# A change to a kernel

A Trainium2 kernel in Tile. Each change is traced through the code before it is run; then its result is given, and at the end why.

## The inputs

From the reference program:

~~~python
D_MODEL = 1024
BATCH = 1
SEQ = 256
DEPTH = 1
N_MEM = 256
EPS = 1e-6
GLA_HEADS = 4
GLA_DK = D_MODEL // 16
GLA_DV = D_MODEL // 8
GLA_RANK = 16
GLA_GATE_NORMALIZER = 16.0
GLA_CHUNK = 64
MOBA_HEADS = 4
MOBA_DH = D_MODEL // 16
MOBA_BLOCK = 256
MOBA_TOPK = 3
MOBA_QBLOCK = 128
MEM_HEADS = 4
MEM_DH = D_MODEL // 16
GLA_QK_W = GLA_HEADS * GLA_DK
GLA_V_W = GLA_HEADS * GLA_DV
MOBA_W = MOBA_HEADS * MOBA_DH
MEM_W = MEM_HEADS * MEM_DH
D_MIX = GLA_V_W + MOBA_W + MEM_W
IN_SPLITS = (GLA_QK_W, GLA_QK_W, GLA_V_W, GLA_V_W, GLA_RANK, MOBA_W, MOBA_W, MOBA_W, MEM_W)
D_IN = sum(IN_SPLITS)
N_GROUPS = 4
EXPERTS_PER_GROUP = 8
N_EXPERTS = N_GROUPS * EXPERTS_PER_GROUP
MOE_TOPK = 2
MOE_FF = D_MODEL // 2
MOE_BLOCK = 128
DEPTH_2 = 2
N_MIXERS = 2
N_ATTN_LAYERS = (DEPTH_2 + 1) // 2
N_SSM_LAYERS = DEPTH_2 // 2
HEAD_DIM = 64
N_HEADS = D_MODEL // (2 * HEAD_DIM)
Q_BLOCK = 128
REL_BUCKETS = 32
REL_MAX_DIST = 128
GROUP_CH = 16
GROUPS = D_MODEL // GROUP_CH
SSM_STATE = 64
def setup_inputs(seed=0):
    out = dict(first_inputs(seed))
    for name, value in second_inputs(seed + 1).items():
        if name != "x":
            out[name + "_2"] = value
    return out
def setup_inputs(seed=0):
    import zlib
    import numpy as np
    out = dict(_drawn_inputs(seed))
    spreads = {}
    factors = {'mem_norm_g': 8.0,
     'gla_out_norm_g': 22.44,
     'moba_q_norm_g': 31.181,
     'moba_k_norm_g': 27.407,
     'mem_q_norm_g': 8.0,
     'mem_k_norm_g': 8.0,
     'b_router_group': 51.615,
     'b_router_expert': 24.718,
     'ssm_lam_re_2': 200.0,
     'ssm_c_re_2': 123.528,
     'ssm_c_im_2': 124.536,
     'ssm_b_glu_2': 64.0,
     'b_gla_gk': 3.259,
     'ffn_norm_g': 7.601,
     'attn_subln_g_2': 43.768,
     'ssm_lam_im_2': 33.328,
     'ssm_log_dt_2': 37.248,
     'ssm_b_re_2': 45.736,
     'ssm_b_im_2': 45.584,
     'norm_g_2': 8.0,
     'attn_lam_2': 8.0,
     'rel_bias_2': 5.897,
     'ple_w_gate_2': 3.753}
    for name, (base, spread) in spreads.items():
        noise = np.random.default_rng([zlib.crc32(name.encode()), seed]).standard_normal(out[name].shape)
        drawn = base * np.exp(spread * noise) if base else spread * noise
        out[name] = jnp.asarray(drawn.astype(out[name].dtype))
    for name, factor in factors.items():
        out[name] = (out[name] * factor).astype(out[name].dtype)
    return out
~~~

## The kernel

This version passes the check below. Parts that the changes do not touch are left out, as marked.

~~~python
import math
from contextlib import nullcontext
import numpy as np
import concourse.bass as bass
from concourse import mybir
F32 = mybir.dt.float32
F32R = mybir.dt.float32r
BF = mybir.dt.bfloat16
I32 = mybir.dt.int32
AF = mybir.ActivationFunctionType
OP = mybir.AluOpType
AX = mybir.AxisListType
P = 128
# ... lines 14 to 16 left out
NE = 32
# ... lines 18 to 36 left out
    same = (q // 64) == (k // 64)
# ... lines 38 to 53 left out
    off, at, parts = {}, 0, []
# ... lines 55 to 61 left out
    off, at, parts = {}, 0, []
# ... lines 63 to 73 left out
def layout(i):
# ... lines 75 to 82 left out
    u1 = [_units(i["w_mem_kv"][0], 4, 512)] + [_units(b, 4, 512) for b in blocks]
# ... lines 84 to 111 left out
    p2 = {"pre": np.stack([_cols(ng[l, n]) for l in range(2) for n in (0, 2, 4, 6)], 1),
# ... lines 113 to 127 left out
    at = []
# ... lines 129 to 150 left out
        for hh in range(2):
# ... lines 152 to 175 left out
class Build:
# ... lines 177 to 180 left out
    def rsqrt(self, s0, n, log, tag, s1=None, half=0):
        V = self.nc.vector
        def T(name, tag_=None, bufs=2):
            return self.sm.tile([P, n], F32, name=name, tag=tag_ or f"{name}{n}", bufs=bufs)
# ... lines 185 to 199 left out
        V.scalar_tensor_tensor(t, t, RS_B, t, op0=OP.add, op1=OP.mult)
        V.scalar_tensor_tensor(w, t, RS_C, w, op0=OP.add, op1=OP.mult)
# ... lines 202 to 206 left out
        V.scalar_tensor_tensor(w, t, 1.5, w, op0=OP.add, op1=OP.mult)
# ... lines 208 to 216 left out
    def load(self, src, pool=None, eng=None, bufs=None):
        t = (pool or self.raw).tile([P, 2048], F32, name="raw", tag="raw", bufs=bufs)
# ... lines 219 to 222 left out
    def split_half(self, raw, h, c, pin=None):
        src = raw[:, h * 1024:h * 1024 + 1024]
# ... lines 225 to 234 left out
    def mm3(self, ps, act, ak, w, wk, c0, c1, first, last, pin=lambda i: i):
        nc = self.nc
        hi, lo = act
        whi, wlo = w[wk]
        pin(nc.tensor.matmul(ps, hi[:, ak, :], whi[:, c0:c1], start=first, stop=False))
        pin(nc.tensor.matmul(ps, hi[:, ak, :], wlo[:, c0:c1], start=False, stop=False))
        pin(nc.tensor.matmul(ps, lo[:, ak, :], whi[:, c0:c1], start=False, stop=last))
# ... lines 242 to 256 left out
        for half in range(2):
# ... lines 258 to 268 left out
    def bcast_row(self, pool, src_row, n, tag, bufs=None, eng=None):
# ... lines 270 to 272 left out
    def pool(self, name, bufs=1, side="left"):
        return self.tc.tile_pool(name=name, bufs=bufs, side=side, reuse_waits="tile")
# ... lines 275 to 278 left out
    def run(self):
        nc, tc, a = self.nc, self.tc, self.a
        from contextlib import ExitStack
        with ExitStack() as es:
# ... lines 283 to 286 left out
            self.ps = es.enter_context(tc.tile_pool(name="ps", bufs=2, space=bass.MemoryType.PSUM))
# ... lines 288 to 319 left out
    def acc(self, name="acc"):
        return self.ps.tile([P, 512], F32, name=name, tag="acc", bufs=4)
    def mmt(self, name="mm"):
        return self.ps.tile([P, 512], F32, name=name, tag="mm", bufs=2)
    def tpt(self, name="tp"):
        return self.ps.tile([P, 512], F32, name=name, tag="tp", bufs=2)
    def block1(self):
        nc, a, b1, sm = self.nc, self.a, self.b1, self.sm
# ... lines 328 to 341 left out
        mT = self.raw.tile([P, 2048], F32, name="raw", tag="raw")
        w0 = self.raw.tile([P, 2048], F32, name="raw", tag="raw")
# ... lines 344 to 400 left out
        def evac(pss, scale, tag, bufs, fn=AF.Copy):
# ... lines 402 to 492 left out
        self.rs = []
# ... lines 494 to 539 left out
    def heads_T(self, hn, c0, g, scale, dst, t):
        nc = self.nc
        pt = self.tpt()
        for pr in range(2):
            nc.tensor.transpose(pt[:, pr * P:(pr + 1) * P], hn[:, c0 + pr * P:c0 + (pr + 1) * P], self.ident)
        nc.vector.tensor_scalar(dst[:, :, t * P:(t + 1) * P], pt[:, 0:256].rearrange("p (a b) -> p a b", a=2),
                                g, scale, op0=OP.mult, op1=OP.mult)
# ... lines 547 to 559 left out
    def attn(self, kind, t, vs, dist):
        nc, b1, sm, V = self.nc, self.b1, self.sm, self.nc.vector
# ... lines 562 to 564 left out
        sp = [self.acc("s").rearrange("p (h k) -> p h k", h=2) for _ in range(2)]
        for pr in range(2):
# ... lines 567 to 574 left out
        for m in range(2):
            src = sp[m][:, :, c]
            if kind == 0:
# ... lines 578 to 581 left out
                src = pm[:, m, :, c]
# ... lines 583 to 589 left out
        for i in range(2):
            pT = self.tpt("pT").rearrange("p (h k) -> p h k", h=2)
# ... lines 592 to 604 left out
        for pr in range(2):
# ... lines 606 to 609 left out
    def gla_prep(self, qk, lrT, wgk, rx):
        nc, b1, sm = self.nc, self.b1, self.sm
# ... lines 612 to 622 left out
        nc.scalar.activation(e, e, AF.Exp, scale=-1.0)
# ... lines 624 to 626 left out
        for t in range(2):
# ... lines 628 to 633 left out
            nc.scalar.activation(self.dec[:, :, 2 * t:2 * t + 2], pd[:, 0:4].rearrange("p (a b) -> p a b", a=2),
                                 AF.Exp, scale=1.0 / 16)
            en = b1.tile([P, 3, 256], F32, name="en", tag="en", bufs=1)
            qd, ki, kd = en[:, 0, :], en[:, 1, :], en[:, 2, :]
            nc.scalar.activation(qd, pc[:, 0:256], AF.Exp, scale=1.0 / 16)
            nc.scalar.activation(ki, pc[:, 0:256], AF.Exp, scale=-1.0 / 16)
            self.exp = nc.scalar.activation(kd, pc[:, 256:512], AF.Exp, scale=1.0 / 16)
# ... lines 641 to 644 left out
            for src, dst in ((qd, self.qdT), (ki, self.kiT)):
                pt = self.tpt()
                for pr in range(2):
                    nc.tensor.transpose(pt[:, pr * P:(pr + 1) * P], src[:, pr * P:(pr + 1) * P], self.ident)
                nc.scalar.activation(dst[:, :, t * P:(t + 1) * P],
                                     pt[:, 0:256].rearrange("p (a b) -> p a b", a=2), AF.Copy)
# ... lines 651 to 654 left out
    def gla_state(self, am, v):
        nc, b1, sm, V = self.nc, self.b1, self.sm, self.nc.vector
        mask = self.C("lt").bitcast(I32).unsqueeze(1).to_broadcast([P, 2, P])
        for t in range(2):
            ts_ = slice(t * P, (t + 1) * P)
            for m in range(2):
                r0 = 64 * m
                pa = self.acc("pa")
# ... lines 663 to 667 left out
        for c in range(3):
            t, c0 = c // 2, 64 * (c % 2)
            pd = self.tpt("pds")
# ... lines 671 to 683 left out
    def gla(self, am, st, v, sil):
        nc, b1, sm, V = self.nc, self.b1, self.sm, self.nc.vector
        for t in range(2):
            pos = [self.mmt("po0"), self.mmt("po1")]
            for pr in range(2):
                for m in range(2):
                    nc.tensor.matmul(pos[m][:, pr * P:(pr + 1) * P], am[t][:, 2 * pr + m, :],
                                     v[t][:, (2 * pr + m) * P:(2 * pr + m + 1) * P], start=True, stop=False,
                                     skip_group_check=True)
                for cc in range(2):
                    for m in range(2):
                        c = 2 * t + (cc + m) % 2
                        r0, q0 = 64 * m, 64 * (c % 2)
                        if c:
                            nc.tensor.matmul(pos[m][q0:q0 + 64, pr * P:(pr + 1) * P],
                                             self.qdT[r0:r0 + 64, pr, c * 64:c * 64 + 64],
                                             st[c - 1][r0:r0 + 64, pr, :], start=False, stop=True,
                                             skip_group_check=True)
# ... lines 702 to 704 left out
            ss = sm.tile([P, 4], F32, name="sso", tag="ssh4", bufs=2)
            V.tensor_reduce(ss, sq.rearrange("p (h d) -> p h d", h=4), AX.X, OP.add)
            rr = self.rsqrt(ss, 4, 7, "rsh4")
            on = b1.tile([P, 512], F32, name="on", tag="tmp", bufs=3)
# ... lines 709 to 712 left out
            pt = self.tpt()
# ... lines 714 to 717 left out
    def moe(self):
        nc, mo = self.nc, self.mo
        tc, L, rs, V = self.tc, self.L, self.rs, self.nc.vector
# ... lines 721 to 724 left out
        def bc(ap, shape):
            return ap.to_broadcast([P] + shape)
# ... lines 727 to 731 left out
        pr = self.mmt("rank")
        tri, one = self.tri, self.one
        for t in range(2):
# ... lines 735 to 745 left out
            V.tensor_tensor(lm.rearrange("p (g e) -> p g e", g=4),
                            L[:, t, 4:36].rearrange("p (g e) -> p g e", g=4),
                            bc(c4.unsqueeze(2), [4, 8]), OP.add)
# ... lines 749 to 761 left out
        s1 = self.C("slot1").unsqueeze(1)
        def one_hot(gr, ts=(0, 1), o=None):
            o = o or mo.tile([P, 2, 4, CAP], F32, name="OH", tag="OH", bufs=1)
            for t in ts:
                V.tensor_tensor(o[:, t], pos[:, t, 4 * gr:4 * gr + 4].unsqueeze(2).to_broadcast([P, 4, CAP]),
                                s1.to_broadcast([P, 4, CAP]), OP.is_equal)
            return o
        OH, pg1 = None, self.tpt("pgx")
        zero = mo.tile([32, 256], BF, name="zero", tag="slk", bufs=2)
        V.memset(zero, 0.0)
        nc.tensor.matmul(pg1[:, 0:8 * CAP], zero[:, 0:P], zero, start=True, stop=False, skip_group_check=True)
        for t in range(2):
# ... lines 774 to 779 left out
            for k in range(8):
                nc.tensor.matmul(pg1[:, k * CAP:(k + 1) * CAP], self.x[t][:, k * P:(k + 1) * P], OH[:, t, 0, :],
                                 start=False, stop=t == 1, skip_group_check=True)
        nc.tensor.matmul(pr[:, 64:96], one, ob[:, 0, :], start=True, stop=False)
        nc.tensor.matmul(pr[:, 64:96], one, ob[:, 1, :], start=False, stop=True)
        def gained(dst, src, k0, n):
            V.tensor_tensor(dst, src.rearrange("p (a b) -> p a b", a=4),
                            self.p1("ffn_g")[:, k0:k0 + 4].unsqueeze(2).to_broadcast([P, 4, n]), OP.mult)
        slots, g = T("slots", [2, 32]), T("g", [2, 2])
        def slot_values():
# ... lines 790 to 796 left out
            psl = self.tpt("psl")
            ss = mo.tile([P, 4, P], F32, name="sl", tag="yhi", bufs=2)
            gs = mo.tile([P, 4, 2, 32], F32, name="gr", tag="yhi", bufs=2)
            for k in range(2):
                for t in range(2):
# ... lines 802 to 808 left out
                    V.tensor_scalar(gr_[:, 1, :], oh[k][:, t, :], rs[t], None, op0=OP.mult)
# ... lines 810 to 814 left out
        def gather(oh_of, n, x):
# ... lines 816 to 818 left out
            for half in range(2):
                c = slice(half * 512, half * 512 + 512)
                pt = self.tpt("pgx")
                for t in range(2):
                    nc.tensor.matmul(pt[:n, :], oh_of(t), x[t][:, c], start=t == 0, stop=t == 1)
                xt.append(mo.tile([P, 512], F32, name="xt", tag="yhi", bufs=2))
                if half == 0:
                    nc.scalar.activation(xt[half][:n, :], pt[:n, :], AF.Copy)
                else:
                    V.tensor_copy(xt[half][:n, :], pt[:n, :])
            for half in range(2):
                pt = self.tpt("pgx")
                for k in range(4):
                    nc.tensor.transpose(pt[:, k * n:(k + 1) * n], xt[half][:n, k * P:(k + 1) * P], self.ident[:n, :n])
                gained(xg[:, 4 * half:4 * half + 4, :], pt[:, 0:4 * n], 4 * half, n)
            return xg
        def expert(units, xg, s0, ohT, cols, acc):
            up = self.mmt("up")
            for k in range(8):
                u = units[k // 2].rearrange("p (k j c) -> p k j c", k=2, j=4)
                for j in range(4):
                    nc.tensor.matmul(up[32 * j:32 * j + 32, 0:256], xg[:, k, s0:s0 + CAP], u[:, k % 2, j, :],
                                     start=k == 0, stop=k == 7, skip_group_check=True)
            rcol, gcol = cols()
            sg = mo.tile([P, P], F32, name="sg", tag="slk", bufs=2)
            nc.scalar.activation(sg, up[:, 0:P], AF.Silu, scale=rcol)
            hid = sg
            V.scalar_tensor_tensor(hid, up[:, P:256], rcol, sg, op0=OP.mult, op1=OP.mult)
            pt = self.tpt("hidT")
# ... lines 848 to 852 left out
            for hh in range(2):
                pd = self.mmt("pd")
                for j in range(4):
                    u = units[4 + j // 2].rearrange("p (k c) -> p k c", k=2)
                    nc.tensor.matmul(pd[32 * j:32 * j + 32, :], hT[:, 32 * j:32 * j + 32],
                                     u[:, j % 2, hh * 512:hh * 512 + 512], start=True, stop=True,
                                     skip_group_check=True)
# ... lines 860 to 862 left out
                ys.append((yhi, ylo))
            for t in range(2):
                for hh in range(2):
                    o, first, last = acc(t, hh)
                    nc.tensor.matmul(o, oT[:, t * P:(t + 1) * P], ys[hh][0], start=first, stop=False)
                    nc.tensor.matmul(o, oT[:, t * P:(t + 1) * P], ys[hh][1], start=False, stop=last)
                    if first and last:
                        xs = self.x[t][:, hh * 512:(hh + 1) * 512]
                        V.tensor_tensor(xs, xs, o, OP.add)
        def main_ohT(e):
            po = self.tpt("ohT")
            for t in range(2):
                nc.tensor.matmul(po[:, t * P:(t + 1) * P], posb[:, t, e:e + 1].to_broadcast([P, P]), self.identb,
# ... lines 876 to 887 left out
        macc = [[self.acc(f"macc{t}{h}") for h in range(2)] for t in range(2)]
# ... lines 889 to 913 left out
        for t in range(2):
            for hh in range(2):
                xs = self.x[t][:, hh * 512:(hh + 1) * 512]
                V.tensor_tensor(xs, xs, macc[t][hh], OP.add)
    def overflow(self, cnt, cmax, pos, oh, g, gather, expert):
        nc, tc, a, mo, V = self.nc, self.tc, self.a, self.mo, self.nc.vector
# ... lines 920 to 930 left out
        for t in range(2):
# ... lines 932 to 934 left out
            V.tensor_copy(Ga[:, t, NE:NE + 1], self.rs[t])
# ... lines 936 to 943 left out
        with tc.For_i(1, rounds, 1) as r:
            V.tensor_scalar(rc, rc, float(CAP), None, op0=OP.add)
            V.memset(ec, -1.0)
            with tc.For_i(0, NE, 1) as e:
                V.tensor_scalar(ec, ec, 1.0, None, op0=OP.add)
                fl = nc.values_load(flat[0:1, bass.ds(r * NE + e, 1)], min_val=0, max_val=1)
                with tc.If(fl > 0):
                    sel = mo.tile([P, NE], F32, name="osel")
                    V.tensor_scalar(sel, self.C("w32"), ec, float(-NE), op0=OP.add, op1=OP.add)
                    V.tensor_scalar(sel, sel, 0.0, None, op0=OP.is_equal)
                    ohr, q = [], mo.tile([P, NE], F32, name="oq")
                    pgs = self.mmt("opgs")
                    po = self.tpt("ooh")
                    for t in range(2):
                        pe = mo.tile([P, 1], F32, name=f"ope{t}")
                        V.tensor_tensor(q, sel, pos[:, t, :], OP.mult)
# ... lines 960 to 965 left out
                        ohr.append(of)
                    gcol = mo.tile([P, 1], F32, name="ogc")
                    rcol = mo.tile([P, 1], F32, name="orc")
                    V.tensor_tensor(q, sel, pgs[:, 0:NE], OP.mult)
# ... lines 970 to 976 left out
                    expert(units, xg, 0, lambda: oT, lambda: (rcol, gcol),
                           lambda t, hh: ((self.mmt if t else self.tpt)("oacc"), True, True))
    att_v, att_qk = (0, 6), (2, 4, 8, 10)
    def block2(self):
        nc, tc, wk = self.nc, self.tc, self.wk
        o2 = self.off["p2"]
        n2 = max(e for _, e in o2.values())
        prm = wk.tile([P, n2], F32, name="prm2")
        nc.gpsimd.dma_start(prm, self.a["p2"])
        def p2(n):
            s, e = o2[n]
            return prm[:, s:e]
        self.p2 = p2
        with self.pool("s5p") as self.sp:
# ... lines 991 to 993 left out
        with self.pool("s5p") as self.sp:
# ... lines 995 to 1001 left out
        with self.pool("pj") as pp:
            self.pj = [[pp.tile([P, 512], F32, name=f"pj{t}{h}") for h in range(2)] for t in range(2)]
# ... lines 1004 to 1007 left out
            self.ple(1, self.pj)
    def gains(self, l, n):
        g = self.p2("pre").rearrange("p (a k) -> p a k", k=8)
# ... lines 1011 to 1014 left out
        return self.wk.tile([P, 512], F32, name="tmp", tag="tmp", bufs=2)
    def add_normed(self, t, halves, grow, half=0, last=False):
# ... lines 1017 to 1024 left out
        r = self.rsqrt(s0, 1, 10, "rsp", s1, half)
# ... lines 1026 to 1032 left out
        if not last:
            self.rs[t] = self.rstd_of(self.x[t], "rsx")
# ... lines 1035 to 1037 left out
    def pre(self, l, n):
        act0, self.act0 = self.act0 or self.to_T(self.x[0], self.gains(l, n)), None
        return [act0, self.to_T(self.x[1], self.gains(l, n))], self.rs[:]
    def ffn(self, f, l, n0, hook=None):
        nc, wk, a = self.nc, self.wk, self.a
        if f == 0:
            act, rs = [], []
            for t in range(2):
                act.append(self.to_T(self.x[t], self.gains(l, n0)))
                with self.tc.issue_after(self.hi.ins):
                    rs.append(self.rstd_of(self.x[t], "rsx"))
        else:
            act, rs = self.pre(l, n0)
        acc = [[self.acc() for _ in range(2)] for _ in range(2)]
        win, wout, hid, pend = {}, {}, {}, []
        def in_(j, t):
            ps = self.mmt()
            for k in range(8):
                self.mm3(ps, act[t], k, win[j][k // 4], k % 4, 0, 512, k == 0, k == 7)
# ... lines 1057 to 1059 left out
            self.act = nc.scalar.activation(sg, ps[:, 0:256], AF.Silu, scale=rs[t])
            h = wk.tile([P, 256], F32, name="hid", tag="hid", bufs=2)
            nc.vector.scalar_tensor_tensor(h, ps[:, 256:512], rs[t], sg, op0=OP.mult, op1=OP.mult)
            pend.append((j, t, h))
        def transposed():
# ... lines 1065 to 1067 left out
            pt = self.tpt()
# ... lines 1069 to 1074 left out
        def out_(j, t):
            if (j, t) not in hid:
                transposed()
            for k in range(2):
                for hh in range(2):
                    self.mm3(acc[t][hh], hid[j, t], k, wout[j], k, hh * 512, hh * 512 + 512,
# ... lines 1081 to 1100 left out
        for j in range(2, NB):
# ... lines 1102 to 1105 left out
            for t in range(2):
                in_(j, t)
                out_(j - 1, t)
                if j == NB - 1:
# ... lines 1110 to 1112 left out
                    self.add_normed(t, acc[t], grow, 1)
            if hook:
                next(hook, None)
    def diff_attn(self):
        nc, wk, a, sm, tc = self.nc, self.wk, self.a, self.sm, self.tc
        V = nc.vector
        act, rs = self.pre(0, 1)
        rq = []
        for t in range(2):
            q = sm.tile([P, 1], F32, name="rq", tag="rq", bufs=2)
            V.tensor_scalar(q, rs[t], 0.125, None, op0=OP.mult)
            rq.append(q)
# ... lines 1125 to 1128 left out
        pr = wk.tile([P, 2, 64], F32, name="lampr")
# ... lines 1130 to 1138 left out
        nc.vector.tensor_scalar(sub8, self.p2("sub_g"), 1.0 - li, None, op0=OP.mult)
        with self.pool("att") as at:
# ... lines 1141 to 1144 left out
            def v_block(hg, w, ts=(0, 1)):
                vs.setdefault(hg, [])
                for t in ts:
                    ps = self.mmt()
                    for k in range(8):
                        self.mm3(ps, act[t], k, w, k, 0, 512, k == 0, k == 7)
                    o = at.tile([P, 512], F32, name=f"v{t}", tag="v", bufs=4)
                    nc.scalar.activation(o, ps, AF.Copy, scale=rs[t])
                    vs[hg].append(o)
            def qk_block(g, w, ts=(0, 1)):
                if g not in qkT:
                    qkT[g] = at.tile([P, 4, 256], F32, name="qkT", tag="qkT", bufs=2)
                for t in ts:
                    ps = self.mmt()
                    for k in range(8):
                        self.mm3(ps, act[t], k, w, k, 0, 512, k == 0, k == 7)
                    o = self.tmp()
                    nc.scalar.activation(o[:, 0:256], ps[:, 0:256], AF.Copy, scale=rq[t])
                    nc.scalar.activation(o[:, 256:512], ps[:, 256:512], AF.Copy, scale=rs[t])
                    pt = self.tpt()
                    for h in range(4):
                        nc.tensor.transpose(pt[:, h * P:(h + 1) * P], o[:, h * P:(h + 1) * P], self.ident)
                    nc.scalar.activation(qkT[g][:, :, t * P:(t + 1) * P], pt.rearrange("p (a b) -> p a b", a=4), AF.Copy)
            def unit(g, t, t5):
# ... lines 1169 to 1171 left out
                sp = [self.acc("s").rearrange("p (h k) -> p h k", h=2) for _ in range(2)]
                for i in range(2):
                    for m in range(2):
                        r0 = 64 * m
                        nc.tensor.matmul(sp[m][:, i, c], qT[r0:r0 + 64, i, t * P:(t + 1) * P], kT[r0:r0 + 64, i, c],
                                         start=True, stop=True)
                nmx = sm.tile([P, 2, 2], F32, name="nmx2", tag="nmx2", bufs=2)
                sme = sm.tile([P, 2, 2], F32, name="sme2", tag="sme2", bufs=2)
                pm = []
                for m in range(2):
                    p_ = at.tile([P, 2, 256], F32, name="prob", tag="prob", bufs=4)
                    V.tensor_tensor(p_[:, :, c], sp[m][:, :, c],
                                    t5.rearrange("p (h m) k -> p m h k", m=2)[:, m, :, 256 - nk:256], OP.add)
                    V.tensor_reduce(nmx[:, m, :], p_[:, :, c], AX.X, OP.max, negate=True)
                    pm.append(p_)
# ... lines 1187 to 1191 left out
                pT = self.acc("pT").rearrange("p (h k) -> p h k", h=2)
                sT = at.tile([P, 2, 256], F32, name="sT", tag="sT", bufs=2)
                po = self.acc("po")
                for i in range(2):
# ... lines 1196 to 1198 left out
                    for kt in range(t + 1):
                        nc.tensor.transpose(pT[:, i, kt * P:(kt + 1) * P], pm[0][:, i, kt * P:(kt + 1) * P], self.ident)
                nc.scalar.activation(sT[:, :, c], pT[:, :, c], AF.Copy)
# ... lines 1202 to 1209 left out
                ss = sm.tile([P, 2], F32, name="sso", tag="ssh2", bufs=2)
                V.tensor_reduce(ss, sq, AX.X, OP.add)
                rr = self.rsqrt(ss, 2, 7, "rsh2")
                V.tensor_tensor(sq, o, rr.unsqueeze(2).to_broadcast([P, 2, P]), OP.mult)
# ... lines 1214 to 1228 left out
                        qk_block(0, wqk, (t,))
                else:
                    qk_block(g, wqkv(self.att_qk[g]))
                for t in range(2):
                    unit(g, t, t5)
            grow = self.post_row(0, 3)
            wo = []
            for i in range(4):
                wo += self.unit(a["att"][12 + i], 2, 1024)
            for t in range(2):
                acc = [self.mmt() if t == 0 else self.acc() for _ in range(2)]
                for h in range(8):
                    if t == 1 and h == 4:
                        self.ahead()
                    for hh in range(2):
                        self.mm3(acc[hh], oT[t], h, wo, h, hh * 512, hh * 512 + 512, h == 0, h == 7)
                self.add_normed(t, acc, grow)
    def ple_proj(self, l, tiles, ps, pin=lambda i: i):
        nc, a = self.nc, self.a
        pT, phi, plo = tiles
# ... lines 1249 to 1263 stand in the diff
            if pj is None:
# ... lines 1265 to 1270 stand in the diff
            for t in range(2):
                for hh in range(2):
                    ps = self.mmt()
                    if t == 1 and hh == 1:
                        self.ahead()
                    sg = self.tmp()
                    n = 256 if (l, t, hh) == (1, 1, 1) else 512
                    for c in (slice(c0, c0 + n) for c0 in range(0, 512, n)):
                        if c.start:
                            ps = self.mmt()
                        for k in range(8):
                            self.mm3(ps[:, c], act[t], k, w[2 * hh + k // 4], k % 4, c.start, c.stop, k == 0, k == 7)
                        nc.scalar.activation(sg[:, c], ps[:, c], AF.Sigmoid, scale=rs[t])
                        p = pj[t][hh][:, c]
                        nc.vector.tensor_tensor(p, sg[:, c], p, OP.mult)
                self.add_normed(t, pj[t], grow, 0, l == 1)
    def exp_acc(self, dst, z, pool):
        V = self.nc.vector
        n = pool.tile([P, 64], F32, name="ex_n", tag="ex_n")
        r = pool.tile([P, 64], F32, name="ex_r", tag="ex_r")
        q = pool.tile([P, 64], F32, name="ex_q", tag="ex_q")
        V.tensor_scalar(r, z, -200.0, 88.0, op0=OP.max, op1=OP.min)
        V.tensor_scalar(n, r, 1.4426950408889634, 12582912.0, op0=OP.mult, op1=OP.add)
# ... lines 1294 to 1297 left out
        V.tensor_scalar(q, r, co[8], co[7], op0=OP.mult, op1=OP.add)
# ... lines 1299 to 1302 left out
        V.tensor_scalar(r.bitcast(I32), n, 8388608.0, None, op0=OP.mult)
        V.tensor_tensor(dst, q, r, OP.mult)
    def s5_prep(self):
        nc, a, sp, wk = self.nc, self.a, self.sp, self.wk
        V = nc.vector
        os_ = self.off["s5"]
        def T(n, shape=[64]):
            return sp.tile([P] + shape, F32, name=n)
        n3 = os_["dsk"][0]
        sm = T("s5sm", [n3])
        nc.sync.dma_start(sm, a["s5"][:, 0:n3])
        def S(n):
            return sm[:, os_[n][0]:os_[n][1]]
        sgn = self.C("sgn")
        dtt = T("dtt")
        self.exp_acc(dtt, S("ldt"), sp)
# ... lines 1319 to 1322 left out
        self.exp_acc(mag, zr, sp)
# ... lines 1324 to 1342 left out
        def cmul(dr, di, xr, xi, yr, yi, u, w, V=V):
# ... lines 1344 to 1349 left out
        def bc(z, m):
            return z.unsqueeze(2).to_broadcast([P, 64, m])
# ... lines 1352 to 1375 left out
        V.tensor_scalar(WI, WI, sgn, None, op0=OP.mult)
# ... lines 1377 to 1381 left out
        self.rho = wk.tile([P, 64], F32, name="rho8")
        V.tensor_tensor(self.rho, mag, mag, OP.mult)
        V.tensor_tensor(self.rho, self.rho, self.rho, OP.mult)
        V.tensor_tensor(self.rho, self.rho, self.rho, OP.mult)
# ... lines 1386 to 1404 left out
        for q in range(4):
            tr, ti = (sp.tile([P, 16, 32], F32, name=z, tag=z) for z in ("tr", "ti"))
            nc.gpsimd.memset(tr[:, :, 0:1], 1.0)
            nc.gpsimd.memset(ti[:, :, 0:1], 0.0)
            for k in range(5):
                m = 1 << k
                ea, eb = (z[:, 3 + k, 16 * q:16 * q + 16].unsqueeze(2).to_broadcast([P, 16, m]) for z in (er, ei))
# ... lines 1412 to 1418 left out
    def s5_mats(self):
        nc, a, sp = self.nc, self.a, self.sp
        V = nc.vector
# ... lines 1422 to 1425 left out
        pw = sp.tile([P, 2176], F32, name="pw")
# ... lines 1427 to 1429 left out
        dsk = sp.tile([P, 32], F32, name="dsk")
        nc.sync.dma_start(dsk, a["s5"][:, os_["dsk"][0]:os_["dsk"][1]])
        V.tensor_tensor(dsk[:, 0:16], dsk[:, 0:16], dsk[:, 16:32], OP.mult)
        kks = [sp.tile([P, 2, 240], F32, name=f"kk{n_}") for n_ in range(2)]
        for kk in kks:
            nc.gpsimd.memset(kk[:, :, 0:112], 0.0)
        def first(gq):
            i0 = 4 * gq
            bc = sp.tile([P, 5, 4, 16], F32, name="bc", tag="bc")
# ... lines 1439 to 1443 left out
            def mix(x1, y1, x2, y2, m, tag):
                o = sp.tile([P, 4, m, 16], F32, name=tag, tag=tag, bufs=2)
                q = sp.tile([P, 4, m, 16], F32, name="mixq", tag=f"mixq{m}")
                sh = [P, 4, m, 16]
                V.tensor_tensor(o, x1[:, i0:i0 + 4, :].unsqueeze(3).to_broadcast(sh),
                                y1.unsqueeze(2).to_broadcast(sh), OP.mult)
                V.tensor_tensor(q, x2[:, i0:i0 + 4, :].unsqueeze(3).to_broadcast(sh),
                                y2.unsqueeze(2).to_broadcast(sh), OP.mult)
# ... lines 1452 to 1457 left out
        def second(gq, m1t, ca):
            i0 = 4 * gq
            pt = self.tpt("m1")
            for j in range(4):
                nc.tensor.transpose(pt[:, j * P:(j + 1) * P], m1t[:, j].rearrange("p s h -> p (s h)"), self.ident)
            m1 = sp.tile([P, 4, P], F32, name="m1o", tag="m1o")
            nc.scalar.activation(m1, pt.rearrange("p (i c) -> p i c", i=4), AF.Copy)
            nc.gpsimd.dma_start(self.m1[:, i0:i0 + 4, :], m1)
            pk = self.tpt("pk")
            for j in range(4):
                nc.tensor.matmul(pk[32 * j:32 * j + 32, 0:P], m1t[:, j, 0:2, :].rearrange("p s h -> p (s h)"),
                                 ca[:, j, 0:8, :].rearrange("p t h -> p (t h)"), start=True, stop=True,
                                 skip_group_check=True)
            kk = kks[gq // 2 % 2]
            kq = kk[:, gq % 2, 112:240]
            nc.scalar.activation(kq, pk[:, 0:P], AF.Copy)
            V.scalar_tensor_tensor(kq[:, 0:16], self.C("id16"), dsk[:, gq:gq + 1], kq[:, 0:16],
                                   op0=OP.mult, op1=OP.add)
            if gq % 2 == 1:
                for j in range(4):
                    k0 = kk[32 * j:32 * j + 16]
                    for z in range(2):
                        src = bass.AP(tensor=k0.tensor, offset=k0.offset + 240 * z, ap=[k0.ap[0], [16, 8], [1, P]])
                        dst = self.mt.rearrange("(r h) i c -> h r i c", h=16)[:, :, 4 * (gq - 1 + z) + j, :]
                        nc.gpsimd.dma_start(dst, src)
# ... lines 1483 to 1488 left out
            yield
    def s5(self):
        nc, tc, a, wk = self.nc, self.tc, self.a, self.wk
        V = nc.vector
        with tc.tile_pool(name="ssm", bufs=1) as sp:
            m1s, mts, m2s, tabs = [], [], [], []
            def get_m1(q):
                m1s.append(self.load(self.m1[:, 16 * q:16 * q + 16, :].rearrange("p i c -> p (i c)")))
            def get_mt(q):
                mt = self.load(self.mt[:, 16 * q:16 * q + 16, :].rearrange("p i c -> p (i c)"))
                mts.append((mt[:, 0:1024], mt[:, 1024:2048]))
            def get_tab(q):
                tab = self.hl.tile([P, 1024], F32, name="tab", tag="whi")
                nc.sync.dma_start(tab[:, 0:512], self.tab[0, q])
                nc.sync.dma_start(tab[:, 512:1024], self.tab[1, q])
                tabs.append([tab[:, z * 512:z * 512 + 512].rearrange("p (i c) -> p i c", i=16) for z in range(2)])
            def get_m2(q):
                m2 = []
                for h in range(2):
                    m2.append(self.hl.tile([P, 1024], F32, name="m2", tag="wlo"))
# ... lines 1509 to 1520 stand in the diff
            get_mt(1)
# ... lines 1522 to 1553 stand in the diff
                pin(nc.scalar.activation(U[:, 4 * q:4 * q + 4, :], pt.rearrange("p (a c) -> p a c", a=4), AF.Copy))
            zero = sp.tile([P, 512], BF, name="zero", tag="u1")
            V.memset(zero, 0.0)
# ... lines 1557 to 1563 stand in the diff
                    for j in range(4):
                        i = 4 * k + j
                        pin(nc.tensor.matmul(po[q][32 * j:32 * j + 32, k * P:(k + 1) * P], lhs(k, j),
                                             m[k // 2][:, i % 8 * P:(i % 8 + 1) * P], start=False, stop=last,
                                             skip_group_check=True))
            def contribution(q):
                ps = self.mmt("sT")
                for k in range(4):
                    for j in range(4):
                        i = 4 * k + j
                        pin(nc.tensor.matmul(ps[32 * j:32 * j + 32, k * P:(k + 1) * P],
                                             U[:, 4 * q + k, 32 * j:32 * j + 32], m1s[q][:, i * P:(i + 1) * P],
                                             start=True, stop=True, skip_group_check=True))
                ws[q] = [sp.tile([P, 512], F32, name="w", tag="w", bufs=2) for _ in range(2)]
                pin(nc.scalar.activation(ws[q][0], ps, AF.Copy))
                v4 = lambda ap: ap.rearrange("p (k r c) -> p k r c", k=4, r=2)
                for r in range(2):
                    pin(nc.scalar.activation(v4(ws[q][1])[:, :, r, :], v4(ps)[:, :, 1 - r, :], AF.Copy))
            def contribution_T(q):
                pts[q] = []
                for w in ws[q]:
                    pt = self.tpt("sTT")
                    for k in range(4):
                        pin(nc.tensor.transpose(pt[:, k * P:(k + 1) * P], w[:, k * P:(k + 1) * P], self.ident))
                    pts[q].append(pt.rearrange("p (i c) -> p i c", i=16))
            def within(q):
                out(q, lambda k, j: U[:, 4 * q + k, 32 * j:32 * j + 32], mts[q], False)
            def decay(q):
                rhos[q] = sp.tile([P, 16, 32], F32, name="rho", tag="rho")
                nc.gpsimd.tensor_copy(rhos[q], self.rho[:, 16 * q:16 * q + 16].unsqueeze(2).to_broadcast([P, 16, 32]))
                nc.gpsimd.memset(rhos[q][:, :, 0:1], 0.0)
            def states(q):
                cos, sin = tabs[q]
                rho = rhos[q]
                u1 = sp.tile([P, 16, 32], F32, name="u1", tag="u1")
                u2 = sp.tile([P, 16, 32], F32, name="u2", tag="u2")
                pin(V.tensor_tensor(u1[:, :, 1:32], pts[q][0][:, :, 0:31], cos[:, :, 1:32], OP.mult))
                pin(V.tensor_tensor(u2[:, :, 1:32], pts[q][1][:, :, 0:31], sin[:, :, 1:32], OP.mult))
                V.memset(u1[:, :, 0:1], 0.0)
                pin(V.tensor_tensor(u1[:, :, 1:32], u1[:, :, 1:32], u2[:, :, 1:32], OP.add))
                z = sp.tile([P, 16, 32], F32, name="z", tag="u2")
                f2 = lambda ap: ap.rearrange("p i c -> p (i c)")
                pin(V.tensor_tensor_scan(f2(z), f2(rho), f2(u1), 0.0, OP.mult, OP.add))
                if q < 3:
                    decay(q + 1)
                zc = sp.tile([P, 16, 32], F32, name="zc", tag="ZC")
                zs = sp.tile([P, 16, 32], F32, name="zs", tag="ZS", bufs=2)
                pin(V.tensor_tensor(zc, z, cos, OP.mult))
                pin(V.tensor_tensor(zs[0:64], z[64:P], sin[64:P], OP.mult))
                pin(V.tensor_tensor(zs[64:P], z[0:64], sin[0:64], OP.mult))
                zcs[q] = zc, zs
            def across(q):
                for i in range(2):
                    out(q, lambda k, j: zcs[q][i][:, 4 * k + j, :], m2s[q], i == 1)
                for k in range(4):
                    pin(nc.scalar.activation(Yt[:, :, 4 * q + k, :],
                                             po[q][:, k * P:(k + 1) * P].rearrange("p (t h) -> p t h", t=8),
                                             AF.Gelu_apprx_tanh))
            def transposed(hf):
                for tq in range(2):
                    pt = self.acc("yt")
                    for k in range(4):
                        pin(nc.tensor.transpose(pt[:, k * P:(k + 1) * P],
                                                Yt[:, 4 * tq + k, 8 * hf:8 * hf + 8, :].rearrange("p q h -> p (q h)"),
                                                self.ident))
                    for t in range(2):
                        src = pt.rearrange("p (s j c) -> p j c s", s=4, j=4)[:, :, 16 * t:16 * t + 16, :]
                        hi, lo = (z_.rearrange("p (j f) (c s) -> p f j c s", f=2, s=8)[:, hf, :, :, 4 * tq:4 * tq + 4]
                                  for z_ in act[t])
                        self.hilo(hi, lo, src, None)
            steps(0)
            steps(1)
            decay(0)
# ... lines 1637 to 1642 stand in the diff
            within(0)
            contribution_T(1)
            for q in range(4):
                across(q)
                if q < 2:
                    states(q + 1)
                if q < 2:
                    contribution(q + 2)
                    within(q + 1)
                    contribution_T(q + 2)
                if q == 1:
                    states(3)
                    transposed(0)
                    within(3)
                    w0 = [self.load(a["glu"][i]) for i in range(2)]
                    w0 = [(w0[i], h) for i in range(2) for h in range(2)]
                    first = [self.split_half(*w0[i], 512, pin) for i in range(2)]
                if q == 2:
                    first.append(self.split_half(*w0[2], 512, pin))
            first.append(self.split_half(*w0[3], 512, pin))
            w0 = [c for h in first for c in h]
            ps0 = [self.mmt() for _ in range(2)]
            def some(ks, passes, first=False, last=False):
                for t in range(2):
                    todo = [(k, p) for k in ks for p in passes]
                    for k, (x, y) in todo:
                        pin(nc.tensor.matmul(ps0[t], act[t][x][:, k, :], w0[k][y], start=first and (k, (x, y)) == todo[0],
# ... lines 1670 to 1676 left out
            m = sp.tile([P, 2, D], F32, name="mg", tag="U")
# ... lines 1678 to 1680 left out
            def parts(b):
                ws[b] = [c for u in ws[b] for h in range(2) for c in self.split_half(u, h, 512, pin if b == 1 else None)]
            def glu(b, t):
                ps = self.mmt()
                for k in range(8):
                    self.mm3(ps, act[t], k, ws[b], k, 0, 512, k == 0, k == 7, pin if b == 1 else lambda i: i)
# ... lines 1687 to 1694 left out
            gb = [self.bcast_row(sp, a["glu_b"][b:b + 1, :], 512, ("u1", "u2", "rho", "ZC")[b], None, nc.sync)
# ... lines 1696 to 1701 left out
            ps1.append(glu(1, 1))
# ... lines 1703 to 1728 left out
~~~

## The check

Each version is built for the chip and then run in the instruction-level simulator with its race detector on. The run must end, and the outputs must be finite and agree with the reference within bounds. A version can fail by a data race, a semaphore race, a deadlock, NaN or inf, wrong values, a read of memory that it has not written, or a refusal by the build. The simulator fills memory that was never written with NaN and refuses most reads of bytes that still belong to an earlier tile. Tile gives a tile its slot at its first write; tiles of one tag take their slots in the order in which the code first writes them, while other ready work may be reordered; a deadlock over slots is found when the kernel is built.

## Change 1, to the kernel above

~~~diff
--- before.py
+++ after.py
@@ -1249,15 +1249,13 @@
         nc.gpsimd.dma_start(pT, a["pT"][l])
         self.hilo(phi, plo, pT, None)
         wp = self.unit(a["ple"][l, 0], 2, 1024)
-        pj = []
-        for t in range(2):
-            act = [z[:, :, t * P:(t + 1) * P] for z in (phi, plo)]
-            pj.append([])
-            for hh in range(2):
-                pj[t].append(ps(t))
-                for k in range(2):
-                    self.mm3(pj[t][hh], act, k, wp, k, hh * 512, hh * 512 + 512, k == 0, k == 1, pin)
-        return pj
+        act = [[z[:, :, t * P:(t + 1) * P] for z in (phi, plo)] for t in range(2)]
+        def half(t, hh):
+            o = ps(t)
+            for k in range(2):
+                self.mm3(o, act[t], k, wp, k, hh * 512, hh * 512 + 512, k == 0, k == 1, pin)
+            return o
+        return half
     def ple(self, l, pj=None):
         nc, a, tc = self.nc, self.a, self.tc
         with tc.tile_pool(name=f"ple{l}", bufs=1) as pp:
@@ -1265,6 +1263,7 @@
                 pj = self.ple_proj(l, [pp.tile([P, 2, 256], dt_, name=n)
                                        for n, dt_ in (("pT", F32), ("phi", F32R), ("plo", F32R))],
                                    lambda t: self.acc())
+                pj = [[pj(t, hh) for hh in range(2)] for t in range(2)]
             act, rs = self.pre(l, 3)
             grow = self.post_row(l, 7)
             w = [self.unit(a["ple"][l, 1 + i], 4, 512) for i in range(4)]
@@ -1509,12 +1508,6 @@
                     i0 = 16 * q + 8 * h
                     nc.sync.dma_start(m2[h], self.m2[:, i0:i0 + 8, :].rearrange("p i c -> p (i c)"))
                 m2s.append(m2)
-            ps = self.ple_proj(1, [sp.tile([P, 2, 256], dt_, name=n, tag=g, bufs=b) for n, dt_, g, b in
-                                   (("pT", F32, "u2", 1), ("phi", F32R, "rho", 1), ("plo", F32R, "w", 2))],
-                               lambda t: self.tpt("pj") if t else self.mmt("pj"), tc.keep_in_program_order)
-            for t in range(2):
-                for h in range(2):
-                    nc.scalar.activation(self.pj[t][h], ps[t][h], AF.Copy)
             get_m1(0)
             get_mt(0)
             get_m1(1)
@@ -1522,32 +1515,61 @@
             get_m1(2)
             get_tab(0)
             get_m2(0)
-            hc = sp.tile([P, 8, 256], F32, name="hc", tag="hc")
-            R = sp.tile([P, 8], F32, name="R", tag="w", bufs=2)
-            pr = self.tpt("R")
-            for t in range(2):
-                for jj in range(4):
-                    p0 = 32 * jj + 16 * t
-                    nc.gpsimd.dma_start(hc[p0:p0 + 16], self.x[t][:, 256 * jj:256 * jj + 256])
-                r = self.sm.tile([P, 8], F32, name="rstep", tag="rstep")
-                V.tensor_scalar(r, self.p2("step"), self.rs[t], None, op0=OP.mult)
-                for jj in range(4):
-                    nc.tensor.matmul(pr[32 * jj:32 * jj + 32, 0:8], self.p2("chunk")[:, 16 - 16 * t:48 - 16 * t], r,
-                                     start=t == 0, stop=t == 1, skip_group_check=True)
-            V.tensor_copy(R, pr[:, 0:8])
             for q in range(1, 4):
                 get_tab(q)
                 get_m2(q)
             get_mt(2)
             get_m1(3)
             get_mt(3)
+            pin = tc.keep_in_program_order
+            project = self.ple_proj(1, [sp.tile([P, 2, 256], dt_, name=n, tag=g, bufs=b) for n, dt_, g, b in
+                                        (("pT", F32, "u2", 1), ("phi", F32R, "rho", 1), ("plo", F32R, "w", 2))],
+                                    lambda t: self.tpt("pj"), pin)
+            sel = sp.tile([P, 8, 48], F32, name="sel", tag="ZS", bufs=2)
+            nc.gpsimd.tensor_tensor(sel, self.p2("chunk").unsqueeze(1).to_broadcast([P, 8, 48]),
+                                    self.p2("step").unsqueeze(2).to_broadcast([P, 8, 48]), OP.mult)
+            hps = [self.acc("hc") if i < 2 else self.mmt("hc") for i in range(4)]
+            R = sp.tile([P, 8], F32, name="R", tag="w", bufs=2)
+            def chunks(t):
+                for s in range(8):
+                    for jj in range(4):
+                        pin(nc.tensor.matmul(hps[s // 2][32 * jj:32 * jj + 32, s % 2 * 256:s % 2 * 256 + 256],
+                                             sel[:, s, 16 - 16 * t:48 - 16 * t], self.x[t][:, 256 * jj:256 * jj + 256],
+                                             start=t == 0 and s % 2 == 0, stop=t == 1, skip_group_check=True))
+            def factor(t):
+                r = self.sm.tile([P, 8], F32, name="rstep", tag="rstep")
+                V.tensor_scalar(r, self.p2("step"), self.rs[t], None, op0=OP.mult)
+                for jj in range(4):
+                    pin(nc.tensor.matmul(pr[32 * jj:32 * jj + 32, 0:8], self.p2("chunk")[:, 16 - 16 * t:48 - 16 * t], r,
+                                         start=t == 0, stop=t == 1, skip_group_check=True))
+            def projected(t, h):
+                ps = project(t, h)
+                nc.scalar.activation(self.pj[t][h], ps, AF.Copy)
+            projected(0, 0)
+            projected(0, 1)
+            chunks(0)
+            pr = self.acc("R")
+            projected(1, 0)
+            factor(0)
+            chunks(1)
+            factor(1)
+            projected(1, 1)
+            V.tensor_copy(R, pr[:, 0:8])
+            hq = sp.tile([P, 16, 8, 16], F32, name="hq", tag="hc")
+            for i in range(4):
+                src = hps[i].rearrange("p (s g h) -> p g s h", s=2, h=16)
+                if i % 2:
+                    V.tensor_tensor(hq[:, :, 6 - 2 * i:8 - 2 * i, :], src[:, :, ::-1, :],
+                                    R[:, 2 * i:2 * i + 2][:, ::-1].unsqueeze(1).unsqueeze(3).to_broadcast([P, 16, 2, 16]),
+                                    OP.mult)
+                else:
+                    for z in range(2):
+                        nc.scalar.activation(hq[:, :, 7 - 2 * i - z, :], src[:, :, z, :], AF.Copy,
+                                             scale=R[:, 2 * i + z:2 * i + z + 1])
             U = sp.tile([P, 16, P], F32, name="U", tag="U")
             ws, pts, po, rhos, zcs = {}, {}, {}, {}, {}
-            pin = tc.keep_in_program_order
             def steps(q):
-                w = sp.tile([P, 4, 8, 16], F32, name="hq", tag=("u2", "rho", "ZC", "ZS")[q], bufs=(1, 1, 1, 2)[q])
-                V.tensor_tensor(w, hc.rearrange("p s (q k h) -> p q k s h", k=4, h=16)[:, q, :, ::-1, :],
-                                R[:, ::-1].unsqueeze(1).unsqueeze(3).to_broadcast([P, 4, 8, 16]), OP.mult)
+                w = hq[:, 4 * q:4 * q + 4]
                 pt = self.mmt("pu")
                 for k in range(4):
                     pin(nc.tensor.transpose(pt[:, k * P:(k + 1) * P], w[:, k].rearrange("p s h -> p (s h)"), self.ident))
@@ -1557,7 +1579,6 @@
             for q in range(4):
                 po[q] = self.acc("yT")
                 nc.tensor.matmul(po[q], zero[0:32, 0:P], zero[0:32, :], start=True, stop=False, skip_group_check=True)
-            Yt = sp.tile([P, 8, 16, 16], F32, name="Yt", tag="hc")
             act = [self.act_tiles() for _ in range(2)]
             def out(q, lhs, m, last):
                 for k in range(4):
@@ -1637,6 +1658,7 @@
             contribution(0)
             steps(2)
             steps(3)
+            Yt = sp.tile([P, 8, 16, 16], F32, name="Yt", tag="hc")
             contribution_T(0)
             contribution(1)
             states(0)
~~~

### Trace

1. The hunks, in order.
- `ple_proj` now returns a closure `half(t, hh)` instead of four finished PSUM tiles. `pT`, `hilo` and `wp = self.unit(...)` still run at the call.
- `ple` builds the 2×2 list from the closure.
- In `s5` the `ple_proj` call and its four copies leave the front, before `get_m1(0)`.
- The `hc` DMAs and the `R` block go. After `get_mt(3)` come `project`, `sel` (tag "ZS"), four PSUM tiles `hps` (two "acc", two "mm"), `R` (tag "w"), `chunks`, `factor`, `projected`, and `hq` (tag "hc", 8 KiB). `steps` reads `hq`.
- `Yt` (tag "hc") is created after `steps(3)`.

2. `ple` with `pj=None`: `pj(t, hh)` runs in order (0,0), (0,1), (1,0), (1,1), each on `self.acc()`. That is four "acc" tiles, with the same matmuls as before. With `pj` passed (layer 1) the branch is skipped. Nothing changes there.

3. Does the selection produce the old `hc`? The removed DMA put row 8c+s of `x[t]`, columns 256jj on, at partition 32jj+16t+c, chunk s. The old factor `R` came from `chunk` and `step` as selectors over the same layout. The new `sel[:, s, 16-16t:48-16t]` is their product: for t=0 columns 16..47, for t=1 columns 0..31, so c lands at 16t+c within the 32 rows. The values of `chunk` and `step` are left out, but the `R` computation pairs them with `hc` in exactly this way. Each matmul has K=128, M=32, N=256, output in half a bank.

4. Accumulation bits in `hps`. For t=0, s=0, jj=0, `start` is true: it clears the bank's bits on quadrant 0 and writes columns 0..255. For s=1 `start` is false, and columns 256..511 have clear bits, so they are overwritten. For t=1 no start, so all columns add. The PSUM page of the Trainium skill says the clear covers bank × written quadrants, so jj=1..3 do not disturb jj=0. The pins keep s=0 ahead of s=1. In `pr`, `factor(0)` starts each quadrant and `factor(1)` adds. Sound.

5. Order and shape in `hq`. For i=0, z=0 goes to index 7, z=1 to 6. For i=1 the slice is 4:6 with source reversed, so step 3 goes to 4 and step 2 to 5, with `R[:, 2:4]` reversed alike. For i=3 the slice is 0:2 with steps 7 and 6. The removed code put step 7-s' at s'. They agree, and group 4q+k equals the old (q, k). VectorE has one PSUM input and one SBUF input; ScalarE has a `[P,1]` scale. GpSimd's `sel` product touches SBUF only. All legal.

6. PSUM slots. "acc" holds `hps[0]`, `hps[1]`, `pr`: three of four. "mm" holds `hps[2]`, `hps[3]`: two of two. `projected` uses "tp". The next "mm" tile is `pu` in `steps(0)`, after `hq` has read both `hps` tiles. `po` takes the "acc" slots after `pr` and `hps` are read. No cycle here.

7. Small tags. "w": `plo`, `R`, then `ws[0]`, which waits for the last projection and for the `hq` reads, both earlier. "rho": `phi`, then `decay(0)`. "u2": `pT`, then `states(0)`. "hc": `hq`, then `Yt`, whose first write is in `across(0)`, after all `steps`. These close.

8. The weight for the projection. Formerly `self.unit(a["ple"][l, 0], 2, 1024)` ran before any `get_*`. Now it runs after eight `load` calls, `get_m1(0..3)` and `get_mt(0..3)`, each taking a `[P, 2048]` "raw" tile, and after four `get_tab` ("whi") and eight `m2` tiles ("wlo"). `unit`'s body is left out; the sibling lines show `load` giving a "raw" tile and `split_half` cutting it into 1024-wide halves. A 2×1024 unit so needs one "raw" tile, two "whi", two "wlo".

9. When do the earlier holders let go? `m1s[0]` is read by `contribution(0)`, `mts[0]` by `within(0)`, `m2s[0]` by `across(0)`, `tabs[0]` by `states(0)`. `contribution(0)` reads `U`, written from `steps(0)`, which transposes `hq`. `hq` reads `hps` and `R`, completed by `chunks(1)` and `factor(1)`. Those matmuls are pinned after `projected(0, 0)`, whose matmuls read `wp`. So no "raw" tile of the eight, and none of the eight "wlo" tiles, is released before `wp` is ready.

10. Can `wp` still get slots? It is the ninth "raw" tile and needs the ninth and tenth "wlo" tiles, all held at once. So "raw" needs nine slots and "wlo" ten. The counts stand in left-out lines, but the space can be bounded. "raw": 9 × 8192 = 73,728 bytes. "wlo": 10 × 4096 = 40,960. "whi": `wo` in `diff_attn` keeps eight halves alive for both t, so 8 × 4096 = 32,768. Sum 147,456.

11. The rest that is live in `s5`: `x`, 8,192; `self.pj`, 8,192; `act`, two tiles of hi and lo at 4,096 each, 16,384; "hc" 8,192, "U" 8,192, "u1", "u2", "rho", "ZC" 2,048 each, "ZS" and "w" 4,096 each, together 32,768. That adds 65,536. The total is 212,992 bytes, about the 208 KiB that the SBUF page gives as usable. On top come `prm2`, the identity, `rho8`, the constants and two `tmp` tiles of 2,048 bytes. Nine and ten slots at once therefore do not fit, if the halves are the 4 KiB that `tab` and `m2` use of these tags.

12. Could the unit have been fetched earlier by `self.ahead()`? Its body is not shown. It is called once the first tile is finished, and `pre` takes a stored `self.act0`, which suggests it prepares that operand rather than weights. This remains a residual doubt, as does a pool chosen inside `unit`.

13. How did the former order escape? `wp` was the first "raw" tile and the first two "wlo" tiles; its matmuls depended on nothing that followed, so its slots came free for the later loads. In the changed order, with eight or fewer "raw" slots, the ninth waits for an earlier holder, the holder waits for `contribution` or `within`, and those wait for the projection pinned ahead of them. The cycle holds on every schedule, since tags are first written in code order and the TensorE order is pinned.

14. Weighing. Arithmetic, PSUM bits, banks and operand rules come out right. The one fault is the slot cycle over "raw" (and likely "wlo") through `wp`, met when the kernel is built. The forecast is a deadlock, with the unseen bodies of `unit` and `ahead` as the uncertainty.

Verdict before the run: it deadlocks (chance of passing: 21 in 100).

### Result

The version deadlocked.

~~~text
DeadlockException: Deadlock detected!
Tile u1_12148 (needed by I-12152, InstMemset from kernel.py::1623) is waiting for a slot of tag 'u1' (without tag= or offset=, a tile's tag is its name) of pool 'ssm' (bufs=1); all of that tag's slots are held by zero_12052.
Tile rho_12078 (needed by I-12079, InstTensorCopy from kernel.py::1614) is waiting for a slot of tag 'rho' (without tag= or offset=, a tile's tag is its name) of pool 'ssm' (bufs=1); all of that tag's slots are held by phi_11912.
Tile raw_11905 (needed by I-11906, InstDMACopy from kernel.py::219) is waiting for a slot of tag 'raw' (without tag= or offset=, a tile's tag is its name) of pool 'raw' (bufs=5); all of that tag's slots are held by raw_11867, raw_11869, raw_11871, raw_11873, raw_11875.
Tile brow_13128 (needed by I-13129, InstDMACopy from kernel.py::271) is waiting for a slot of tag 'grow' of pool 'wk' (bufs=1); all of that tag's slots are held by brow_12626.
If the tiles on a line above must be live at the same time, raise bufs= for their tag or give some of them another tag.
  line 1747, in kernel: with _tile.TileContext(nc) as tc:
~~~

## Why change 1 failed

Another version passed the same check. Against the failing version:

~~~diff
--- before.py
+++ after.py
@@ -1508,6 +1508,10 @@
                     i0 = 16 * q + 8 * h
                     nc.sync.dma_start(m2[h], self.m2[:, i0:i0 + 8, :].rearrange("p i c -> p (i c)"))
                 m2s.append(m2)
+            pin = tc.keep_in_program_order
+            project = self.ple_proj(1, [sp.tile([P, 2, 256], dt_, name=n, tag=g, bufs=b) for n, dt_, g, b in
+                                        (("pT", F32, "u2", 1), ("phi", F32R, "rho", 1), ("plo", F32R, "w", 2))],
+                                    lambda t: self.tpt("pj"), pin)
             get_m1(0)
             get_mt(0)
             get_m1(1)
@@ -1521,10 +1525,6 @@
             get_mt(2)
             get_m1(3)
             get_mt(3)
-            pin = tc.keep_in_program_order
-            project = self.ple_proj(1, [sp.tile([P, 2, 256], dt_, name=n, tag=g, bufs=b) for n, dt_, g, b in
-                                        (("pT", F32, "u2", 1), ("phi", F32R, "rho", 1), ("plo", F32R, "w", 2))],
-                                    lambda t: self.tpt("pj"), pin)
             sel = sp.tile([P, 8, 48], F32, name="sel", tag="ZS", bufs=2)
             nc.gpsimd.tensor_tensor(sel, self.p2("chunk").unsqueeze(1).to_broadcast([P, 8, 48]),
                                     self.p2("step").unsqueeze(2).to_broadcast([P, 8, 48]), OP.mult)
~~~

The cycle is over the tag "raw", which the message gives as `bufs=5`. In the failing order the first five `load` calls in `s5` are `get_m1(0)`, `get_mt(0)`, `get_m1(1)`, `get_mt(1)`, `get_m1(2)`: five holders, raw_11867 to raw_11875. Counting ids on to phi_11912, raw_11905 is most likely `get_mt(2)`.

A tag's tiles are first written in code order, as the stated check says, so the weight load `wp = self.unit(a["ple"][l, 0], 2, 1024)`, three loads later, cannot take a slot first. The holders free theirs only after `contribution` and `within`. Those need `U` from `steps`, which reads `hq`, which reads `hps` and `R`. The matmuls filling them are pinned behind `projected(0, 0)`, which reads `wp`. Hence no order exists.

The rho line follows: phi waits for the projection. The u1 line likely follows, as `zero` is read by the `po` matmuls, whose "acc" slots wait on `hps` and `pr`.

The repair puts `project = self.ple_proj(...)` before `get_m1(0)`, where the passing kernel also had it. `wp` is then first in line and waits on none of these loads; this cures the cycle.

On a chip. The build stops while the instructions are being ordered, so no program exists and nothing reaches a chip.

The trace in hindsight. The forecast was right. Steps 8, 9 and 13 decided it: `wp` fetched after the table loads while its readers are pinned ahead of the holders' readers.

Step 13, "the ninth waits for an earlier holder": with five slots the first to wait is the sixth, most likely `get_mt(2)`; `wp` queues behind it. Step 6, "`po` takes the "acc" slots after `pr` and `hps` are read": by its own three of four, `po[0]` can take the fourth as soon as `pr` has been first written, before `pr` and `hps` are read.

Steps 10 and 11 sum correctly to 212,992 bytes, but were a substitute for the slot count the message prints. Steps 8 and 12 rested on left-out `unit` and `ahead`; the result settles that doubt. The "likely" wlo cycle of step 14 is not in the message.

To carry over. When a load is moved behind other loads of the same tag, check whether the tiles now ahead of it can be released without the instruction that reads the moved one, especially where program order is pinned.
